# A change to a kernel

A Trainium2 kernel in Tile for eight cores. Each change is traced through the code before it is run; then its result is given, and at the end why.

## The inputs

From the reference program:

~~~python
D_MODEL = 1024
BATCH = 1
SEQ = 512
DEPTH = 2
CTX_LEN = 256
GRID_W = 64
N_EVEN = (DEPTH + 1) // 2
N_ODD = DEPTH // 2
EPS = 1e-6
RET_HEADS = 4
RET_HEAD_DIM = D_MODEL // 8
RET_W = RET_HEADS * RET_HEAD_DIM
RET_CHUNK = 128
ROPE_BASE = 10000.0
ROPE_PAIRS = (RET_HEAD_DIM // 8, 3 * RET_HEAD_DIM // 16, 3 * RET_HEAD_DIM // 16)
CONV_CH = D_MODEL // 2
CONV_K = 31
EVEN_IN = 4 * RET_W + 2 * CONV_CH
EVEN_MIX = RET_W + CONV_CH
POOL_CH = D_MODEL // 2
POOL_WINDOWS = (2, 4, 8, 16)
POOL_GROUPS = len(POOL_WINDOWS)
POOL_GC = POOL_CH // POOL_GROUPS
SG_CH = D_MODEL // 2
SG_GROUPS = 4
SG_GC = SG_CH // SG_GROUPS
SG_CHUNK = 128
ODD_IN = POOL_CH + 2 * SG_CH
ODD_MIX = POOL_CH + SG_CH
D_FF = ((8 * D_MODEL // 3 + 255) // 256) * 256
kernel_name = 'hybrid_retention_conformer_pool_gmlp_prefix_dit'
_first_inputs = setup_float32
_narrow_inputs = setup_float32
~~~

The reference program's inputs, by name, type and shape, before any split over the cores:

~~~text
x: bfloat16 [1, 512, 1024]
c: bfloat16 [1, 1024]
ctx: bfloat16 [1, 256, 1024]
c_ctx: bfloat16 [1024]
ada_w: bfloat16 [2, 1024, 6144]
ada_b: bfloat16 [2, 6144]
norm_w: bfloat16 [2, 2, 1024]
even_w_in: bfloat16 [1, 1024, 3072]
even_w_out: bfloat16 [1, 1024, 1024]
ret_decay_logit: bfloat16 [1, 2, 4]
conv_dw_w: bfloat16 [1, 31, 512]
conv_ln_w: bfloat16 [1, 512]
conv_ln_b: bfloat16 [1, 512]
odd_w_in: bfloat16 [1, 1024, 1536]
odd_w_out: bfloat16 [1, 1024, 1024]
pool_w: bfloat16 [1, 4, 128, 128]
pool_scale: bfloat16 [1, 512]
sg_ln_w: bfloat16 [1, 512]
sg_ln_b: bfloat16 [1, 512]
sg_w: bfloat16 [1, 4, 128, 128]
sg_b: bfloat16 [1, 4, 128]
ffn_w_gate: bfloat16 [2, 1024, 2816]
ffn_w_up: bfloat16 [2, 1024, 2816]
ffn_w_down: bfloat16 [2, 2816, 1024]
final_norm_w: bfloat16 [1024]
~~~

## The kernel

This version passes the check below. Parts that the changes do not touch are left out, as marked.

~~~python
import numpy as np
import ml_dtypes
import concourse.bass as bass
from concourse import mybir
BF = mybir.dt.bfloat16
F32 = mybir.dt.float32
AF = mybir.ActivationFunctionType
OP = mybir.AluOpType
G = [list(range(8))]
ALL = ("core_a", "core_b", "hbm")
EPS = 1e-6
POOL_WINDOWS = (2, 4, 8, 16)
def input_shard_spec():
    return {
        "ffn_w_gate": (None, None, ALL),
        "ffn_w_up": (None, None, ALL),
        "ffn_w_down": (None, ALL, None),
    }
def _rope_tables():
    l, lc = 512, 256
    pairs = (16, 24, 24)
    t = np.arange(l)
    xs = (np.full(l, float(lc)), (t // 64).astype(np.float64), (t % 64).astype(np.float64))
    cs = (np.arange(lc).astype(np.float64), np.zeros(lc), np.zeros(lc))
    def ang(ps):
        out = []
        for p, n in zip(ps, pairs):
            freq = 10000.0 ** (-np.arange(n) / n)
            out.append(p[:, None] * freq[None, :])
        return np.concatenate(out, axis=1)
# ... lines 31 to 35 left out
def _pool_tables():
    L = 512
    A = np.zeros((4, L, L))
# ... lines 39 to 48 left out
        g, sh = r // 2, r % 2
# ... lines 50 to 54 left out
def kernel(tc, ins, outs):
    nc = tc.nc
    V, A, GP, PE, SP = nc.vector, nc.scalar, nc.gpsimd, nc.tensor, nc.sync
# ... lines 58 to 72 left out
    ET = mybir.EngineType
# ... lines 74 to 79 left out
    ):
        cur = [P]
        def T(shape, dt, name):
            return cur[0].tile(shape, dt, name=name)
        def TP(shape, dt, name):
            return P.tile(shape, dt, name=name)
        pctr = [0]
        def PS(shape, dt=F32, b=None):
            if b is None:
                b = pctr[0] % 7
                pctr[0] += 1
            return PSP.tile(shape, dt, name="ps", tag=f"ps{b}")
        def bank(b=None):
            return PS([128, 512], b=b)
        def dep(i, on):
            tc.add_manual_dep(i.ins, on.ins.name, mybir.DependencyInfo(mybir.DependencyClass.Sync, mybir.DependencyReason.DATA), reason="dma order")
        bulk = []
        depth = [3]
        gate_on = [None]
        def bload(t, src):
            i = SP.dma_start(out=t, in_=src)
            if len(bulk) >= depth[0]:
                dep(i, bulk[-depth[0]])
            if gate_on[0] is not None:
                dep(i, gate_on[0])
                gate_on[0] = None
            bulk.append(i)
            return i
        def act(out, in_, func, **kw):
            return A.activation(out=out, in_=in_, func=func, **kw)
        def tt(out, a, b, op):
            return V.tensor_tensor(out=out, in0=a, in1=b, op=op)
        def ts(out, a, s1, op0, s2=None, op1=None):
            if op1 is None:
                return V.tensor_scalar(out=out, in0=a, scalar1=s1, scalar2=None, op0=op0)
            return V.tensor_scalar(out=out, in0=a, scalar1=s1, scalar2=s2, op0=op0, op1=op1)
        def stt(out, a, s1, b, op0, op1, **kw):
            return V.scalar_tensor_tensor(out=out, in0=a, scalar=s1, in1=b, op0=op0, op1=op1, **kw)
        LNEXP = "natural_log_exp_and_others"
# ... lines 119 to 140 left out
        ones = TP([128, 128], BF, "ones")
# ... lines 142 to 146 left out
        wbank = WPS.tile([128, 512], F32, name="wbank")
        def warm(n):
            for _ in range(n):
                PE.matmul(wbank[:], lhsT=ones[:], rhs=junk[:], start=True, stop=True)
        pid = nc.partition_id()
        hd = pid // 2
        sh = pid % 2
# ... lines 154 to 174 left out
        GP.dma_start(out=cw[0:16, 0, :], in_=cwe)
        GP.dma_start(out=cw[0:15, 1, :], in_=cwo)
        GP.dma_start(out=cw[1:16, 2, :], in_=cwo)
        GP.dma_start(out=cw[0:16, 3, :], in_=cwe)
        GP.dma_start(out=vecB[0:1, :], in_=ins["pool_scale"].rearrange("o (k p) -> (o k) p", p=128)[bass.ds(hd, 1), :])
        GP.dma_start(out=vecB[1:2, :], in_=ins["sg_ln_w"].rearrange("o (k p) -> (o k) p", p=128)[bass.ds(hd, 1), :])
        GP.dma_start(out=vecB[2:6, :], in_=adab[0][bass.ds(pid * 4 + 16, 4), :])
        GP.dma_start(out=vecB[6:12, :], in_=adab[1][bass.ds(pid * 6, 6), :])
        GP.dma_start(out=vecB[12:16, :], in_=ins["conv_ln_w"].rearrange("o (k p) -> (o k) p", p=128))
        GP.dma_start(out=vecB[16:20, :], in_=ins["conv_ln_b"].rearrange("o (k p) -> (o k) p", p=128))
        GP.dma_start(out=vecB[20:28, :], in_=ins["final_norm_w"].rearrange("(k p) -> k p", p=128))
# ... lines 186 to 194 left out
        ewo = T([128, 8, 1024], BF, "ewo")
        ada1 = TP([128, 8, 768], BF, "ada1")
# ... lines 197 to 202 left out
        def loads_tiny():
            SP.dma_start(out=sgbr[:], in_=ins["sg_b"][0][bass.ds(hd, 1), :])
            SP.dma_start(out=sglnb[:], in_=ins["sg_ln_b"][:, bass.ds(hd * 128, 128)])
            SP.dma_start(out=plw[:], in_=ins["pool_w"][0][bass.ds(hd, 1)].rearrange("o c d -> (o c) d"))
            bload(phalo[:], halo_d[bass.ds(pid, 1)].rearrange("o p t -> (o p) t"))
            bload(pown[:], own_d[bass.ds(pid, 1)].rearrange("o p b t -> (o p) b t"))
        def loads_1():
            bload(wab[:, :, 0:64], ewi[:, :, bass.ds(pid * 64 + 2048, 64)])
            bload(wab[:, :, 64:128], ewi[:, :, bass.ds(pid * 64 + 2560, 64)])
            bload(wk[:], ewi[:, :, bass.ds(hd * 128 + 512, 128)])
            bload(wq[:], ewi[:, :, bass.ds(hd * 128, 128)])
            bload(xt[:, 4:6, :], ins["ctx"][0].rearrange("(i p) d -> p i d", p=128))
            bload(wgg[:], ewi[:, :, bass.ds(hd * 128 + 1536, 128)])
            bload(wv[:], ewi[:, :, bass.ds(hd * 128 + 1024, 128)])
            bload(ktab[:], ktab_d[:])
            bload(xo[:], ins["x"][0][bass.ds(pid * 64, 64), :])
            depth[0] = 2
            for hf in range(2):
                bload(ada0b[:, 4 * hf:4 * hf + 4], adak[0][:, 4 * hf:4 * hf + 4, bass.ds(pid * 512 + 2048, 512)])
            ewok = ins["even_w_out"][0].rearrange("(k p) n -> p k n", p=128)
            for k in (4, 6, 0, 2):
                bload(ewo[:, k:k + 2, :], ewok[:, k:k + 2, :])
        def loads_1b(a, b):
            for k in range(a, b, 2):
                bload(ada1[:, k:k + 2], adak[1][:, k:k + 2, bass.ds(pid * 768, 768)])
        def load_sgw():
            SP.dma_start(out=sgw[:], in_=ins["sg_w"][0][bass.ds(hd, 1)].rearrange("o q p -> (o q) p"))
        def load_ffn(i):
            wg_ = P.tile([128, 8, 352], BF, name=f"fwg{i}", tag="fwg")
            wu_ = P.tile([128, 8, 352], BF, name=f"fwu{i}", tag="fwu")
            wd_ = P.tile([128, 3, 1024], BF, name=f"fwd{i}", tag="fwd")
            for hf in range(2):
                for w_, nm in ((wg_, "ffn_w_gate"), (wu_, "ffn_w_up")):
                    bload(w_[:, 4 * hf:4 * hf + 4], ins[nm][i].rearrange("(k p) n -> p k n", p=128)[:, 4 * hf:4 * hf + 4])
            return wg_, wu_, wd_
        def load_down(i, wd_):
            bload(wd_[:, 0:2, :], ins["ffn_w_down"][i][0:256, :].rearrange("(k p) n -> p k n", p=128))
            bload(wd_[0:96, 2, :], ins["ffn_w_down"][i][256:352, :])
        def sigm(t, w):
            act(t, t, AF.Exp, scale=-1.0)
            act(t, t, AF.Ln, bias=w)
            act(t, t, AF.Exp, scale=-1.0)
# ... lines 245 to 249 left out
        V.tensor_copy(out=cs[:], in_=cps[:])
        ts(ce[:], cs[:], -80.0, OP.max)
        act(ce[:], ce[:], AF.Exp, scale=-1.0)
        tt(i2[:], ident[:, 0:64], ident[:, 64:128], OP.add)
        ts(ce[:], ce[:], 1.0, OP.add)
        V.reciprocal(out=ce[:], in_=ce[:])
# ... lines 256 to 260 left out
        vA = TP([128, 34], F32, "vA")
# ... lines 262 to 265 left out
        def sq_act(i):
            act(sqj[:], xt[:, i, :], AF.Square, accum_out=ssq[:, i:i + 1])
        def sq_dve(i):
            stt(sqv[:], xt[:, i, :], 1.0, xt[:, i, :], OP.mult, OP.mult, accum_out=ssq[:, i:i + 1])
        def rst_of(i):
            act(rst[:, i:i + 2], ssq[:, i:i + 2], AF.Ln, scale=1.0 / 1024, bias=epst[:])
            act(rst[:, i:i + 2], rst[:, i:i + 2], AF.Exp, scale=-0.5)
        def xnorm(i):
            ts(xn[:, i, :], xt[:, i, :], rst[:, i:i + 1], OP.mult)
# ... lines 275 to 294 left out
        tt(lgo[:, 0:1], nlg[:, 0:1], basec[:], OP.mult)
        stt(lgo[:, 1:2], basec[:], 1.0, lg[:, 1:2], OP.add, OP.mult)
        stt(lgo[:, 3:4], basec[:], -511.0, nlg[:, 1:2], OP.add, OP.mult)
        act(c1[:], It[:, 256:896], AF.Exp, scale=lg[:, 0:1], bias=lgo[:, 2:3])
        V.tensor_copy(out=vA[:], in_=vAp[:])
        mps = PS([128, 2, 2], b=2)
        for j in range(2):
            for k in range(8):
                PE.matmul(mps[:, j, :], lhsT=ada0a[:, k, 128 * j:128 * j + 128], rhs=scT[:, k, :], start=(k == 0), stop=(k == 7))
        xnorm(0)
        xnorm(1)
        modAs = T([128, 2, 2], F32, "modAs")
        tt(modAs[:], mps[:], vA[:, 32:34].unsqueeze(2).to_broadcast([128, 2, 2]), OP.add)
        modA = T([128, 8, 2, 2], F32, "modA")
        loads_1()
        ffn0 = load_ffn(0)
        with tc.collective(replica_groups=G, shared_outs=[modA[:]], sems=1) as cc:
            inc = cc.remote_dma_broadcast_einops(modA[:], modAs[:], remote_sem=cc.sems[0], repeat="R p j v -> S p R j v")
            cc.wait_inc(cc.sems[0], inc, acquire=[modA[:]])
        tpb = [PS([128, 2, 512], BF, b=3 + j) for j in range(4)]
        def xT(k, i):
            PE.transpose(tpb[k // 2][:, k % 2, 128 * i:128 * i + 128], xn[:, i, 128 * k:128 * k + 128], ident)
# ... lines 317 to 322 left out
        act(c2[:], It[:, 256:896], AF.Exp, scale=nlg[:, 1:2], bias=lgo[:, 3:4])
        GP.tensor_tensor(out=Dc[:], in0=c1[:], in1=c2[:], op=OP.add)
        xnorm(2)
        xnorm(3)
# ... lines 327 to 359 left out
        def hqv(k):
            return hq[:, k, :, bass.ds(sh, 1), :].rearrange("p S o i -> p S (o i)")
        def v32(t):
            return t.rearrange("p (S i) -> p S i", i=32)
# ... lines 364 to 408 left out
        def qtv(a):
            return ktv[:, a, :, bass.ds(sh, 1), :].rearrange("p S o i -> p S (o i)")
# ... lines 411 to 422 left out
        with tc.collective(replica_groups=G, shared_outs=[crecv[:]], sems=1) as cc:
            inc = cc.remote_dma_broadcast_einops(crecv[:], csend[:].rearrange("p (S t) -> p S t", t=32), remote_sem=cc.sems[0], rearrange="R p S t -> S p R t")
            cc.wait_inc(cc.sems[0], inc, acquire=[crecv[:]])
        for k in range(8):
            if k % 2 == 0:
# ... lines 428 to 430 left out
        def dview(j):
            src, s0 = (Ds, 384 - 128 * j) if j < 4 else (Dc, 128 - 128 * (j - 4))
            return src[:, s0:s0 + 512].rearrange("p (s u) -> p s u", u=64)[:, :, 0:32]
        vsb = T([128, 6, 128], BF, "vsb")
        ssb = T([128, 6, 256], BF, "ssb")
        def vmm(hf):
            vp_ = PS([128, 3, 128], b=5 if hf == 0 else 0)
            for i in range(3):
                for k in range(8):
                    c0 = (3 * hf + i) * 128
                    PE.matmul(vp_[:, i, :], lhsT=hT[:, k, c0:c0 + 128], rhs=wv[:, k, :], start=(k == 0), stop=(k == 7))
            return vp_
        def score(jj, b):
            sp_ = PS([128, 2, 256], b=b)
            for u in range(2):
                j = 2 * jj + u
                PE.matmul(sp_[:, u, :], lhsT=kro[:, 128 * j:128 * j + 128], rhs=qro[:], start=True, stop=True)
            return sp_
        def smul(jj, sp_):
            for u in range(2):
                j = 2 * jj + u
                tt(v32(ssb[:, j, :]), v32(sp_[:, u, :]), dview(j), OP.mult)
# ... lines 453 to 468 left out
        act(cmu[:], cst[:], AF.Copy, scale=1.0 / 512)
        tt(kro[:, 512:768], kro[:, 512:768], krs[:, 512:768], OP.add)
        vp1 = vmm(1)
        FB = [(0, 128), (128, 128), (256, 96)]
        def ffn_bias(l, wts, Bv):
            wg_, wu_, wd_ = wts
            bb = T([128, 8], BF, f"bb{l}")
            bs = TP([128, 6], F32, f"bs{l}")
            def prep():
                V.tensor_copy(out=bb[:], in_=Bv)
            def run():
                bps = PS([128, 6], b=2)
                for f, (f0, fn) in enumerate(FB):
                    for u, w in enumerate((wg_, wu_)):
                        for k in range(8):
                            PE.matmul(bps[0:fn, 2 * f + u:2 * f + u + 1], lhsT=w[:, k, f0:f0 + fn], rhs=bb[:, k:k + 1], start=(k == 0), stop=(k == 7))
                def fin():
                    V.tensor_copy(out=bs[:, 0:4], in_=bps[:, 0:4])
                    V.tensor_copy(out=bs[0:96, 4:6], in_=bps[0:96, 4:6])
                return fin
            return bs, prep, run
        cce = T([128, 8, 32], F32, "cce")
        tt(cce[:], crecv[:], cmu[:].unsqueeze(1).to_broadcast([128, 8, 32]), OP.subtract)
        csq = T([128, 8, 32], BF, "csq")
        act(csq[:], cce[:], AF.Square)
# ... lines 494 to 504 left out
        vB = TP([128, 28], F32, "vB")
        def mods_mm(name, w, nb, p_, ks, open_=False):
            for k in ks:
                for j in range(nb):
                    PE.matmul(p_[:, j:j + 1], lhsT=w[:, k, 128 * j:128 * j + 128], rhs=scT[:, k, 0:1], start=(k == 0 and j == 0), stop=(k == 7 and j == nb - 1), skip_group_check=True)
        def mods_add(name, p_, nb, vrow):
            s_ = T([128, nb], F32, name + "s")
            tt(s_[:], p_[:], vB[:, vrow:vrow + nb], OP.add)
            return s_
        def mods_ag(name, s_, nb):
            d_ = TP([128, 8, nb], F32, name)
            with tc.collective(replica_groups=G, shared_outs=[d_[:]], sems=1) as cc:
                inc = cc.remote_dma_broadcast_einops(d_[:], s_[:], remote_sem=cc.sems[0], repeat="R p j -> S p R j")
                cc.wait_inc(cc.sems[0], inc, acquire=[d_[:]])
            return d_[:].rearrange("p r j -> p (r j)")
        smul(2, s2_)
# ... lines 521 to 532 left out
        mB = mods_ag("modB", sB, 4)
# ... lines 534 to 539 left out
        for c in (0, 1):
            ts(csc[:, c, :], cpk[:, c, :], vB[:, 12 + c:13 + c], OP.mult, vB[:, 16 + c:17 + c], OP.add)
        y2 = PS([128, 256], b=1)
        PE.matmul(y2[:], lhsT=ones[:], rhs=ysq[:], start=True, stop=True)
        yg = T([128, 256], F32, "yg")
        tt(yg[:], yps[:], gsl[:], OP.mult)
        ts(csg[:], csc[:], -40.0, OP.max)
        yr = T([128, 256], F32, "yr")
        act(yr[:], y2[:], AF.Ln, scale=1.0 / 128, bias=epst[:])
        act(csg[:], csg[:], AF.Exp, scale=-1.0)
        act(yr[:], yr[:], AF.Exp, scale=-0.5)
        rsend = T([128, 8, 32], BF, "rsend")
        ri = tt(rsend[:].rearrange("p S i -> p (S i)"), yg[:], yr[:], OP.mult)
        gate_on[0] = ri
        loads_1b(0, 6)
        def proj_first(w, rhs, ks, bks):
            ops_ = [PS([128, 4, 64], b=b) for b in bks]
            for n, k in enumerate(ks):
                for d in range(8):
                    PE.matmul(ops_[d // 4][:, d % 4, :], lhsT=w[:, k, 128 * d:128 * d + 128], rhs=rhs[:, k, :], start=(n == 0 and d % 4 == 0), stop=False, skip_group_check=True)
            return ops_
        mixT = T([128, 8, 64], BF, "mixT")
        rrecv = T([128, 8, 32], BF, "rrecv")
        with tc.collective(replica_groups=G, shared_outs=[rrecv[:]], sems=1) as cc:
            inc = cc.remote_dma_broadcast_einops(rrecv[:], rsend[:], remote_sem=cc.sems[0], rearrange="R p S t -> S p R t")
            cc.wait_inc(cc.sems[0], inc, acquire=[rrecv[:]])
        rrv = rrecv[:].rearrange("p (h s) i -> p h (s i)", s=2)
        act(csg[:], csg[:], AF.Ln, bias=onet[:])
        act(csg[:], csg[:], AF.Exp, scale=-1.0)
        tt(mixT[:, 4:8, :], csc[:], csg[:], OP.mult)
        xops = PS([128, 8, 64], BF, b=3)
        for k in range(8):
            PE.transpose(xops[:, k, :], xo[:, 128 * k:128 * k + 128], ident[0:64, 0:64])
        bs0, prep0, run0 = ffn_bias(0, ffn0, mB[:, 8:16])
        prep0()
        warm(2)
        x0 = TP([128, 8, 64], F32, "x0")
        act(x0[:], xops[:], AF.Copy)
        ops0 = proj_first(ewo, mixT, (4, 5, 6, 7), (0, 1))
        V.tensor_copy(out=mixT[:, 0:4, :], in_=rrv)
        def scale_vec(name, sc, nw):
            a = T([128, 8], F32, name)
            ts(a[:], sc, 1.0, OP.add)
            tt(a[:], a[:], nw, OP.mult)
            return a
        def bc(v, n, w=64):
            return v.unsqueeze(2).to_broadcast([128, n, w])
        def norm_begin(name, b):
            return PS([128, 65], b=b), P.tile([128, 8, 64], BF, name=name + "sq", tag="nsq")
        def norm_mm(st):
            for k in range(8):
                PE.matmul(st[0][:, 0:64], lhsT=ones[:], rhs=st[1][:, k, :], start=(k == 0), stop=(k == 7))
        def proj_second(name, ops_, w, rhs, ks, gate, xin, Av, b):
            x1 = TP([128, 8, 64], F32, name)
            xA = P.tile([128, 8, 64], BF, name=name + "A", tag="xA")
            st = norm_begin(name, b)
            for hh in range(2):
                for d in range(4 * hh, 4 * hh + 4):
                    for n, k in enumerate(ks):
                        PE.matmul(ops_[hh][:, d % 4, :], lhsT=w[:, k, 128 * d:128 * d + 128], rhs=rhs[:, k, :], start=False, stop=(n == 3 and d % 4 == 3), skip_group_check=True)
            for a, b in ((0, 2), (2, 8)):
                for d in range(a, b):
                    stt(x1[:, d, :], ops_[d // 4][:, d % 4, :], gate[:, d:d + 1], xin[:, d, :], OP.mult, OP.add)
                tt(xA[:, a:b, :], x1[:, a:b, :], bc(Av[:, a:b], b - a), OP.mult)
                act(st[1][:, a:b, :], x1[:, a:b, :], AF.Square)
            return x1, xA, st
        def ffn(l, hall, rall, bs, gate, wts, early, mid, inner, iouts, nsem):
            wg_, wu_, wd_ = wts
            rv = rall[:].rearrange("p r t -> p (r t)")
            if early is not None:
                early()
            warm(1)
            banks = [[bank(2 * f + u) for u in range(2)] for f in range(3)]
            for q, (ka, kb) in enumerate(((0, 2), (2, 4), (4, 8))):
                if q == 2 and mid is not None:
                    mid()
                for f, (f0, fn) in enumerate(FB):
                    for u, w in enumerate((wg_, wu_)):
                        for k in range(ka, kb):
                            PE.matmul(banks[f][u][0:fn, :], lhsT=w[:, k, f0:f0 + fn], rhs=hall[:, k].rearrange("p r t -> p (r t)"), start=(k == 0), stop=(k == 7))
            hid = cur[0].tile([128, 3, 512], BF, name=f"hid{l}", tag="hid")
            sl = cur[0].tile([128, 3, 512], BF, name=f"sl{l}", tag="sl")
            g1 = cur[0].tile([128, 3, 512], F32, name=f"g1{l}", tag="g1")
            u1 = cur[0].tile([128, 3, 512], F32, name=f"u1{l}", tag="u1")
            for f, (f0, fn) in enumerate(FB):
                tt(g1[0:fn, f, :], banks[f][0][0:fn, :], rv[0:fn], OP.mult)
                act(sl[0:fn, f, :], g1[0:fn, f, :], AF.Silu, bias=bs[0:fn, 2 * f:2 * f + 1])
                tt(u1[0:fn, f, :], banks[f][1][0:fn, :], rv[0:fn], OP.mult)
                stt(hid[0:fn, f, :], u1[0:fn, f, :], bs[0:fn, 2 * f + 1:2 * f + 2], sl[0:fn, f, :], OP.add, OP.mult)
            A.preload_act_table_set(LNEXP)
            rss = cur[0].tile([128, 8, 512], BF, name=f"rss{l}", tag="rss")
            PIECES = [(0, 2), (2, 4), (4, 6), (6, 7), (7, 8)]
            rsr = [cur[0].tile([128, 8, b - a, 64], BF, name=f"rsr{l}_{a}", tag=f"rsr{a}") for a, b in PIECES]
            dn = {}
            def d01(ds_):
                for d in ds_:
                    dn[d] = bank(d if d < 6 else d - 6)
                    for f in range(2):
                        PE.matmul(dn[d][:], lhsT=wd_[:, f, 128 * d:128 * d + 128], rhs=hid[:, f, :], start=(f == 0), stop=False)
            d01(range(0, 4))
            with tc.collective(replica_groups=G, shared_outs=[r[:] for r in rsr] + iouts, sems=5 + nsem) as cc:
                for pc, (a, b) in enumerate(PIECES):
                    if pc > 1:
                        d01(range(a, b))
                    for d in range(a, b):
                        PE.matmul(dn[d][:], lhsT=wd_[0:96, 2, 128 * d:128 * d + 128], rhs=hid[0:96, 2, :], start=False, stop=True)
                    if b - a == 2:
                        act(rss[:, a, :], dn[a][:], AF.Copy, scale=gate[:, a:a + 1])
                        li = ts(rss[:, a + 1, :], dn[a + 1][:], gate[:, a + 1:a + 2], OP.mult)
                    elif a % 2 == 0:
                        act(rss[:, a, :], dn[a][:], AF.Copy, scale=gate[:, a:a + 1])
                    else:
                        li = ts(rss[:, a, :], dn[a][:], gate[:, a:a + 1], OP.mult)
                    inc = cc.remote_dma_broadcast_einops(rsr[pc][:], rss[:, a:b].rearrange("p d (S t) -> p d S t", t=64), remote_sem=cc.sems[pc], rearrange="R p d S t -> S p R d t")
                    cc.wait_inc(cc.sems[pc], inc, acquire=[rsr[pc][:]])
                inner(cc, PIECES, rsr, li)
        A01 = scale_vec("A01", mB[:, 16:24], vA[:, 8:16])
        x1, xA, st = proj_second("x1", ops0, ewo, mixT, (0, 1, 2, 3), mB[:, 0:8], x0, A01, 6)
        hall0 = TP([128, 8, 8, 64], BF, "hall")
        rall0 = TP([128, 8, 64], F32, "rall")
        rs0 = TP([128, 64], F32, "rs")
        def entry(xA, st, hall, rall, rs):
            warm(2)
            norm_mm(st)
            act(rs[:], st[0][:, 0:64], AF.Ln, scale=1.0 / 1024, bias=epst[:])
            ri_ = act(rs[:], rs[:], AF.Exp, scale=-0.5)
            A.preload_act_table_set("silu_and_others")
            with tc.collective(replica_groups=G, shared_outs=[hall[:], rall[:]], sems=3) as cc:
                for q, (a, b) in enumerate(((0, 2), (2, 8))):
                    inc = cc.remote_dma_broadcast_einops(hall[:, a:b], xA[:, a:b, :], remote_sem=cc.sems[q], repeat="R p k t -> S p k R t")
                    cc.wait_inc(cc.sems[q], inc, acquire=[hall[:, a:b]])
                inc = cc.remote_dma_broadcast_einops(rall[:], rs[:], remote_sem=cc.sems[2], repeat="R p t -> S p R t")
                cc.wait_inc(cc.sems[2], inc, acquire=[rall[:]])
            return ri_
        ri_ = entry(xA, st, hall0, rall0, rs0)
        fin0 = run0()
        pC = PS([128, 6], b=6)
        fin0()
        epool.__exit__(None, None, None)
        lpool = tc.sbuf_pool(name="late", bufs=1, reuse_waits="tile")
        cur[0] = lpool.__enter__()
        owi = T([128, 8, 3, 128], BF, "owi")
        owo = T([128, 8, 1024], BF, "owo")
        owik = ins["odd_w_in"][0].rearrange("(k p) n -> p k n", p=128)
        owok = ins["odd_w_out"][0].rearrange("(k p) n -> p k n", p=128)
        def loads_2():
            for j, jj in enumerate((0, 2, 1)):
                bload(owi[:, :, j, :], owik[:, :, bass.ds(hd * 128 + 512 * jj, 128)])
        def loads_3():
            for k in (0, 2, 4, 6):
                bload(owo[:, k:k + 2, :], owok[:, k:k + 2, :])
        bbm = T([128, 8], BF, "bbm")
        bbw = T([128, 8, 128], BF, "bbw")
        A10 = T([128, 8], F32, "A10")
        A11 = T([128, 8], F32, "A11")
        x1A = T([128, 8, 64], F32, "x1A")
        mC = TP([128, 8, 6], F32, "modC")[:].rearrange("p r j -> p (r j)")
        wT = TP([128, 128], BF, "wT")
        mixs = TP([128, 2, 8, 64], BF, "mixs")
        GP.memset(mixs[:], 0.0)
        def mid0():
            mods_mm("modC", ada1, 6, pC, range(0, 8))
            sC = mods_add("modC", pC, 6, 6)
            mCt = mC.rearrange("p (r j) -> p r j", j=6)
            with tc.collective(replica_groups=G, shared_outs=[mCt], sems=1) as cc:
                inc = cc.remote_dma_broadcast_einops(mCt, sC[:], remote_sem=cc.sems[0], repeat="R p j -> S p R j")
                cc.wait_inc(cc.sems[0], inc, acquire=[mCt])
            GP.tensor_copy(out=bbm[:], in_=mC[:, 0:8])
            GP.tensor_copy(out=bbw[:], in_=mC[:, 0:8].unsqueeze(2).to_broadcast([128, 8, 128]))
            for a_, i_, v_ in ((A10, 8, 16), (A11, 32, 24)):
                GP.tensor_scalar(out=a_[:], in0=mC[:, i_:i_ + 8], scalar1=1.0, scalar2=None, op0=OP.add)
                GP.tensor_tensor(out=a_[:], in0=a_[:], in1=vA[:, v_:v_ + 8], op=OP.mult)
            GP.tensor_tensor(out=x1A[:], in0=x1[:], in1=bc(A10, 8), op=OP.mult)
        gate_on[0] = ri_
        depth[0] = 3
        loads_1b(6, 8)
        load_down(0, ffn0[2])
        load_sgw()
        loads_2()
        loads_tiny()
        loads_3()
        x2 = TP([128, 8, 64], F32, "x2")
        h1 = P.tile([128, 8, 64], BF, name="h1", tag="xA")
        nsq2 = T([128, 8, 2, 64], BF, "nsq2")
        rsx = T([128, 65], F32, "rsx")
        rsl = T([128, 65], F32, "rsl")
        rsall = T([128, 8, 65], F32, "rsall")
        bib = T([128, 257], F32, "bib")
        rws = T([1, 128], BF, "rws")
        tm = {}
        uw = T([128, 2, 128], F32, "uw")
        utt = T([128, 2, 128], F32, "utt")
        vst = T([128, 8, 2, 6], F32, "vst")
        rmix = T([128, 2, 8, 64], BF, "rmix")
        mix1 = T([128, 8, 64], BF, "mix1")
        rsT = T([128, 3], F32, "rsT")
        vt = T([128, 2, 128], F32, "vt")
# ... lines 737 to 741 left out
        uT = T([128, 2, 128], F32, "uT")
# ... lines 743 to 745 left out
        vc = T([128, 2, 128], BF, "vc")
        fout = {}
        def inner0(cc, PCS, rsr, li):
            st = PS([128, 65], b=6)
            pre = PS([128, 512], b=5)
            sem = 5
            wtp = PS([128, 128], BF, b=2)
            for pc, (a, b) in enumerate(PCS):
                sb_ = PS([128, b - a, 64], b=(3, 4, 0, 1, 3)[pc])
                for r in range(8):
                    PE.matmul(sb_[:], lhsT=ident, rhs=rsr[pc][:, r], start=(r == 0), stop=(r == 7))
                if pc == 2:
                    for k in range(4):
                        PE.matmul(pre[:, 0:256], lhsT=bbw[:, k, :], rhs=owi[:, k, 0:2, :], start=(k == 0), stop=False)
                if pc == 4:
                    for k in range(4, 8):
                        PE.matmul(pre[:, 0:256], lhsT=bbw[:, k, :], rhs=owi[:, k, 0:2, :], start=False, stop=(k == 7))
                    for k in range(8):
                        PE.matmul(pre[:, 256:257], lhsT=owi[:, k, 2, :], rhs=bbm[:, k:k + 1], start=(k == 0), stop=(k == 7))
                    PE.matmul(pre[0:1, 384:512], lhsT=ones[:, 0:1], rhs=wT[:], start=True, stop=True)
                if pc == 0:
                    PE.transpose(wtp[:], sgw[:], ident)
                for d in range(a, b):
                    stt(h1[:, d, :], sb_[:, d - a, :], A10[:, d:d + 1], x1A[:, d, :], OP.mult, OP.add)
                inc = cc.remote_dma_broadcast_einops(hall0[:, a:b], h1[:, a:b, :], remote_sem=cc.sems[sem], repeat="R p k t -> S p k R t")
                cc.wait_inc(cc.sems[sem], inc, acquire=[hall0[:, a:b]])
                sem += 1
                tt(x2[:, a:b, :], sb_[:], x1[:, a:b, :], OP.add)
                act(nsq2[:, a:b], x2[:, a:b, :].unsqueeze(2).to_broadcast([128, b - a, 2, 64]), AF.Square)
                if pc == 0:
                    act(wT[:], wtp[:], AF.Copy)
            tm["t"] = PS([128, 256], b=0), PS([128, 256], b=1)
            tm["u"] = PS([128, 256], b=4)
            tm["h"] = PS([128, 128], b=3)
            tok = hall0[:].rearrange("p k r t -> p k (r t)")
            def inp(pc):
                a, b = PCS[pc]
                for k in range(a, b):
                    f, l_ = (k == 0), (k == 7)
                    for blk in range(2):
                        PE.matmul(tm["t"][blk][:], lhsT=tok[:, k, bass.ds(sh * 256 + 128 * blk, 128)], rhs=owi[:, k, 0:2, :], start=f, stop=l_)
                    PE.matmul(tm["u"][:], lhsT=owi[:, k, 2, :], rhs=tok[:, k, bass.ds(sh * 256, 256)], start=f, stop=l_)
                    PE.matmul(tm["h"][:], lhsT=tok[:, k, bass.ds(256 - sh * 128, 128)], rhs=owi[:, k, 0, :], start=f, stop=l_)
# ... lines 789 to 798 left out
            inc = cc.remote_dma_broadcast_einops(rsall[:], rsx[:], remote_sem=cc.sems[sem], repeat="R p f -> S p R f")
            cc.wait_inc(cc.sems[sem], inc, acquire=[rsall[:]])
            sem += 1
            for pc in range(5):
# ... lines 803 to 807 left out
            def rst_copy(c, n, b0):
                for e in range(2):
                    V.tensor_copy(out=rsT[64 * e:64 * e + 64, c:c + n], in_=rsv[64 * e:64 * e + 64, bass.ds(b0, n), e])
            rst_copy(0, 2, sh * 2)
            for b in range(2):
                stt(vt[:, b, :], tm["t"][b][:, 128:256], rsT[:, b:b + 1], bib[:, 128:256], OP.mult, OP.add)
            for b in range(2):
                act(vg[:, b, :], vt[:, b, :], AF.Gelu)
            tt(us[:].rearrange("p (r t) -> p r t", t=64), tm["u"][:].rearrange("p (r t) -> p r t", t=64), rsall[:, bass.ds(sh * 4, 4), 0:64], OP.mult)
            act(uT[:].rearrange("p b t -> p (b t)"), us[:], AF.Gelu, bias=bib[:, 256:257])
            for b in range(2):
                bi_ = V.bn_stats(out=bst[:, b, :], in_=vg[:, b, :])
            inc = cc.remote_dma_broadcast_einops(vst[:], bst[:], remote_sem=cc.sems[sem], repeat="R p b c -> S p R b c")
            cc.wait_inc(cc.sems[sem], inc, acquire=[vst[:]])
            sem += 1
            gate_on[0] = bi_
            fout["f"] = load_ffn(1)
            for b in range(2):
                stt(pcs[:, b, :], tm["t"][b][:, 0:128], rsT[:, b:b + 1], bib[:, 0:128], OP.mult, OP.add)
            rst_copy(2, 1, 2 - sh)
            stt(pch[:], tm["h"][:], rsT[:, 2:3], bib[:, 0:128], OP.mult, OP.add)
            warm(4)
            mp = PS([128, 256], b=5)
            PE.matmul(mp[:], lhsT=pcs[:, 0, :], rhs=pown[:, 0, :], start=True, stop=False)
            PE.matmul(mp[:], lhsT=pcs[:, 1, :], rhs=pown[:, 1, :], start=False, stop=False)
            PE.matmul(mp[:], lhsT=pch[:], rhs=phalo[:], start=False, stop=True)
            A.preload_act_table_set(LNEXP)
            tt(utt[:], uT[:], tps[:].unsqueeze(1).to_broadcast([128, 2, 128]), OP.mult)
            ts(uw[:], uT[:], vB[:, 1:2], OP.mult)
            vsv = vst[:].rearrange("p (g s) b c -> p s g b c", s=2)
            for b in range(2):
                V.bn_aggr(out=bag[:, b, :], in_=vsv[:, bass.ds(sh, 1), :, b, :].rearrange("p o g c -> p (o g) c"))
            act(vrs[:], bag[:, :, 1], AF.Ln, bias=epst[:])
            act(vrs[:], vrs[:], AF.Exp, scale=-0.5)
            V.tensor_copy(out=ms[:], in_=mp[:])
            pp2 = PS([128, 256], b=3)
            PE.matmul(pp2[:], lhsT=plw[:], rhs=ms[:], start=True, stop=True)
            for b in range(2):
                ts(vc[:, b, :], vg[:, b, :], bag[:, b, 0:1], OP.subtract, vrs[:, b:b + 1], OP.mult)
            act(mixs[:, 0, bass.ds(sh * 4, 4), :], pp2[:].rearrange("p (r t) -> p r t", t=64), AF.Copy, scale=vB[:, 0:1])
            inc = cc.remote_dma_broadcast_einops(rmix[:, 0], mixs[:, 0], remote_sem=cc.sems[sem], rearrange="R p S t -> S p R t")
            cc.wait_inc(cc.sems[sem], inc, acquire=[rmix[:, 0]])
            sem += 1
            warm(4)
            gp_ = PS([128, 2, 128], b=4)
            for b in range(2):
                PE.matmul(gp_[:, b, :], lhsT=vc[:, b, :], rhs=wT[:], start=True, stop=True)
            tt(uw[:], gp_[:], uw[:], OP.mult)
            tt(mixs[:, 1, bass.ds(sh * 4, 4), :], uw[:].rearrange("p b (e t) -> p (b e) t", t=64), utt[:].rearrange("p b (e t) -> p (b e) t", t=64), OP.add)
            inc = cc.remote_dma_broadcast_einops(rmix[:, 1], mixs[:, 1], remote_sem=cc.sems[sem], rearrange="R p S t -> S p R t")
            cc.wait_inc(cc.sems[sem], inc, acquire=[rmix[:, 1]])
            rmv = rmix[:].rearrange("p j (g s) t -> p j g s t", s=2)
            V.tensor_copy(out=mix1[:, 0:4, :], in_=rmv[:, 0, :, bass.ds(ph, 1), :].rearrange("p g o t -> p g (o t)"))
            warm(4)
            fout["o"] = proj_first(owo, mix1, (0, 1, 2, 3), (0, 1))
            V.tensor_copy(out=mix1[:, 4:8, :], in_=rmv[:, 1, :, bass.ds(ph, 1), :].rearrange("p g o t -> p g (o t)"))
        ffn(0, hall0, rall0, bs0, mB[:, 24:32], ffn0, None, mid0, inner0, [hall0[:], rsall[:], vst[:], rmix[:]], 9)
        ffn1 = fout["f"]
        ops1 = fout["o"]
        bs1, prep1, run1 = ffn_bias(1, ffn1, mC[:, 24:32])
        prep1()
        x3, xA, st = proj_second("x3", ops1, owo, mix1, (4, 5, 6, 7), mC[:, 16:24], x2, A11, 6)
        fwv = T([128, 8], F32, "fwv")
        def early1():
            V.tensor_copy(out=fwv[:], in_=vB[:, 20:28])
        gate_on[0] = entry(xA, st, hall0, rall0, rs0)
        load_down(1, ffn1[2])
        run1()()
        x4 = T([128, 8, 64], F32, "x4")
        yw = T([128, 8, 64], BF, "yw")
        sq4 = T([128, 8, 64], BF, "sq4")
        ys = T([64, 2, 512], BF, "ys")
        yall = T([64, 2, 8, 512], BF, "yall")
        def inner1(cc, PCS, rsr, li):
            rst4 = PS([64, 1], b=6)
            ytp = [PS([64, 512], BF, b=b) for b in (4, 5)]
            def ysum(pc):
                a, b = PCS[pc]
                sb_ = PS([128, b - a, 64], b=(2, 3)[pc % 2])
                for r in range(8):
                    PE.matmul(sb_[:], lhsT=ident, rhs=rsr[pc][:, r], start=(r == 0), stop=(r == 7))
                tt(x4[:, a:b, :], sb_[:], x3[:, a:b, :], OP.add)
                act(sq4[:, a:b, :], x4[:, a:b, :], AF.Square)
                tt(yw[:, a:b, :], x4[:, a:b, :], bc(fwv[:, a:b], b - a), OP.mult)
            def ytr(pc):
                a, b = PCS[pc]
                for d in range(a, b):
                    PE.matmul(rst4[:], lhsT=sq4[:, d, :], rhs=ones[:, 0:1], start=(d == 0), stop=(d == 7))
                for d in range(a, b):
                    PE.transpose(ytp[d // 4][:, 128 * (d % 4):128 * (d % 4) + 128], yw[:, d, :], ident)
# ... lines 898 to 909 left out
            act(fr[:], fr[:], AF.Exp, scale=-0.5)
            act(ys[:, 0, :], ytp[0][:], AF.Copy, scale=fr[:])
            ts(ys[:, 1, :], ytp[1][:], fr[:], OP.mult)
            for q in range(2):
                inc = cc.remote_dma_broadcast_einops(yall[:, q], ys[:, q, :], remote_sem=cc.sems[5 + q], repeat="R p f -> S p R f")
                cc.wait_inc(cc.sems[5 + q], inc, acquire=[yall[:, q]])
        ffn(1, hall0, rall0, bs1, mC[:, 40:48], ffn1, early1, None, inner1, [yall[:]], 2)
        for q in range(2):
            SP.dma_start(out=out[0].rearrange("(r p) d -> p r d", p=64)[:, :, 512 * q:512 * q + 512], in_=yall[:, q])
        lpool.__exit__(None, None, None)
~~~

## The check

Each version is built for the chip and then run in the instruction-level simulator with its race detector on. The run must end, and the outputs must be finite and agree with the reference within bounds. A version can fail by a data race, a semaphore race, a deadlock, NaN or inf, wrong values, a read of memory that it has not written, or a refusal by the build. The simulator fills memory that was never written with NaN and refuses most reads of bytes that still belong to an earlier tile. Tile gives a tile its slot at its first write; tiles of one tag take their slots in the order in which the code first writes them, while other ready work may be reordered; a deadlock over slots is found when the kernel is built. The race detector takes semaphore waits and drains, with what follows from them, as order. Queue order serves between TensorE's matmuls and transposes, except in the row-tile case below; on another engine it does not order a compute instruction's write after an earlier compute instruction's read, whatever the distance. It also counts as data races, when nothing orders them, two engines on one PSUM bank and 32-partition quadrant, reads included; two matmuls from different row tiles of one tiling mode into one bank and quadrant; and two Pool instructions in which different Q7 cores both read or both write the same 16 partitions, the cores being counted from each operand's start partition. A wait on an engine's compute instruction covers its earlier compute instructions. Most reads of SBUF or PSUM bytes last written under another tensor's name are refused, padding included.

## Change 1, to the kernel above

~~~diff
--- before.py
+++ after.py
@@ -227,14 +227,14 @@
                 bload(ada1[:, k:k + 2], adak[1][:, k:k + 2, bass.ds(pid * 768, 768)])
         def load_sgw():
             SP.dma_start(out=sgw[:], in_=ins["sg_w"][0][bass.ds(hd, 1)].rearrange("o q p -> (o q) p"))
-        def load_ffn(i):
+        def alloc_ffn(i):
             wg_ = P.tile([128, 8, 352], BF, name=f"fwg{i}", tag="fwg")
             wu_ = P.tile([128, 8, 352], BF, name=f"fwu{i}", tag="fwu")
             wd_ = P.tile([128, 3, 1024], BF, name=f"fwd{i}", tag="fwd")
-            for hf in range(2):
-                for w_, nm in ((wg_, "ffn_w_gate"), (wu_, "ffn_w_up")):
-                    bload(w_[:, 4 * hf:4 * hf + 4], ins[nm][i].rearrange("(k p) n -> p k n", p=128)[:, 4 * hf:4 * hf + 4])
             return wg_, wu_, wd_
+        def load_ffn(i, wts, hf):
+            for w_, nm in zip(wts, ("ffn_w_gate", "ffn_w_up")):
+                bload(w_[:, 4 * hf:4 * hf + 4], ins[nm][i].rearrange("(k p) n -> p k n", p=128)[:, 4 * hf:4 * hf + 4])
         def load_down(i, wd_):
             bload(wd_[:, 0:2, :], ins["ffn_w_down"][i][0:256, :].rearrange("(k p) n -> p k n", p=128))
             bload(wd_[0:96, 2, :], ins["ffn_w_down"][i][256:352, :])
@@ -307,7 +307,7 @@
         tt(modAs[:], mps[:], vA[:, 32:34].unsqueeze(2).to_broadcast([128, 2, 2]), OP.add)
         modA = T([128, 8, 2, 2], F32, "modA")
         loads_1()
-        ffn0 = load_ffn(0)
+        loads_1b(0, 8)
         with tc.collective(replica_groups=G, shared_outs=[modA[:]], sems=1) as cc:
             inc = cc.remote_dma_broadcast_einops(modA[:], modAs[:], remote_sem=cc.sems[0], repeat="R p j v -> S p R j v")
             cc.wait_inc(cc.sems[0], inc, acquire=[modA[:]])
@@ -477,7 +477,7 @@
             def prep():
                 V.tensor_copy(out=bb[:], in_=Bv)
             def run():
-                bps = PS([128, 6], b=2)
+                bps = PS([128, 6], b=6)
                 for f, (f0, fn) in enumerate(FB):
                     for u, w in enumerate((wg_, wu_)):
                         for k in range(8):
@@ -551,7 +551,8 @@
         rsend = T([128, 8, 32], BF, "rsend")
         ri = tt(rsend[:].rearrange("p S i -> p (S i)"), yg[:], yr[:], OP.mult)
         gate_on[0] = ri
-        loads_1b(0, 6)
+        ffn0 = alloc_ffn(0)
+        load_ffn(0, ffn0, 0)
         def proj_first(w, rhs, ks, bks):
             ops_ = [PS([128, 4, 64], b=b) for b in bks]
             for n, k in enumerate(ks):
@@ -572,6 +573,8 @@
             PE.transpose(xops[:, k, :], xo[:, 128 * k:128 * k + 128], ident[0:64, 0:64])
         bs0, prep0, run0 = ffn_bias(0, ffn0, mB[:, 8:16])
         prep0()
+        pC = PS([128, 6], b=5)
+        mods_mm("modC", ada1, 6, pC, range(0, 6))
         warm(2)
         x0 = TP([128, 8, 64], F32, "x0")
         act(x0[:], xops[:], AF.Copy)
@@ -600,9 +603,9 @@
             for a, b in ((0, 2), (2, 8)):
                 for d in range(a, b):
                     stt(x1[:, d, :], ops_[d // 4][:, d % 4, :], gate[:, d:d + 1], xin[:, d, :], OP.mult, OP.add)
-                tt(xA[:, a:b, :], x1[:, a:b, :], bc(Av[:, a:b], b - a), OP.mult)
+                xi = tt(xA[:, a:b, :], x1[:, a:b, :], bc(Av[:, a:b], b - a), OP.mult)
                 act(st[1][:, a:b, :], x1[:, a:b, :], AF.Square)
-            return x1, xA, st
+            return x1, xA, st, xi
         def ffn(l, hall, rall, bs, gate, wts, early, mid, inner, iouts, nsem):
             wg_, wu_, wd_ = wts
             rv = rall[:].rearrange("p r t -> p (r t)")
@@ -612,11 +615,12 @@
             banks = [[bank(2 * f + u) for u in range(2)] for f in range(3)]
             for q, (ka, kb) in enumerate(((0, 2), (2, 4), (4, 8))):
                 if q == 2 and mid is not None:
-                    mid()
+                    fin = mid()
                 for f, (f0, fn) in enumerate(FB):
                     for u, w in enumerate((wg_, wu_)):
                         for k in range(ka, kb):
                             PE.matmul(banks[f][u][0:fn, :], lhsT=w[:, k, f0:f0 + fn], rhs=hall[:, k].rearrange("p r t -> p (r t)"), start=(k == 0), stop=(k == 7))
+            fin()
             hid = cur[0].tile([128, 3, 512], BF, name=f"hid{l}", tag="hid")
             sl = cur[0].tile([128, 3, 512], BF, name=f"sl{l}", tag="sl")
             g1 = cur[0].tile([128, 3, 512], F32, name=f"g1{l}", tag="g1")
@@ -654,7 +658,7 @@
                     cc.wait_inc(cc.sems[pc], inc, acquire=[rsr[pc][:]])
                 inner(cc, PIECES, rsr, li)
         A01 = scale_vec("A01", mB[:, 16:24], vA[:, 8:16])
-        x1, xA, st = proj_second("x1", ops0, ewo, mixT, (0, 1, 2, 3), mB[:, 0:8], x0, A01, 6)
+        x1, xA, st, xi = proj_second("x1", ops0, ewo, mixT, (0, 1, 2, 3), mB[:, 0:8], x0, A01, 6)
         hall0 = TP([128, 8, 8, 64], BF, "hall")
         rall0 = TP([128, 8, 64], F32, "rall")
         rs0 = TP([128, 64], F32, "rs")
@@ -672,9 +676,9 @@
                 cc.wait_inc(cc.sems[2], inc, acquire=[rall[:]])
             return ri_
         ri_ = entry(xA, st, hall0, rall0, rs0)
-        fin0 = run0()
-        pC = PS([128, 6], b=6)
-        fin0()
+        mods_mm("modC", ada1, 6, pC, range(6, 8))
+        sC = mods_add("modC", pC, 6, 6)
+        mC = mods_ag("modC", sC, 6)
         epool.__exit__(None, None, None)
         lpool = tc.sbuf_pool(name="late", bufs=1, reuse_waits="tile")
         cur[0] = lpool.__enter__()
@@ -689,35 +693,31 @@
             for k in (0, 2, 4, 6):
                 bload(owo[:, k:k + 2, :], owok[:, k:k + 2, :])
         bbm = T([128, 8], BF, "bbm")
-        bbw = T([128, 8, 128], BF, "bbw")
+        bp = T([128, 8, 384], F32, "bp")
+        bp16 = T([128, 384], BF, "bp16")
         A10 = T([128, 8], F32, "A10")
         A11 = T([128, 8], F32, "A11")
         x1A = T([128, 8, 64], F32, "x1A")
-        mC = TP([128, 8, 6], F32, "modC")[:].rearrange("p r j -> p (r j)")
         wT = TP([128, 128], BF, "wT")
         mixs = TP([128, 2, 8, 64], BF, "mixs")
         GP.memset(mixs[:], 0.0)
-        def mid0():
-            mods_mm("modC", ada1, 6, pC, range(0, 8))
-            sC = mods_add("modC", pC, 6, 6)
-            mCt = mC.rearrange("p (r j) -> p r j", j=6)
-            with tc.collective(replica_groups=G, shared_outs=[mCt], sems=1) as cc:
-                inc = cc.remote_dma_broadcast_einops(mCt, sC[:], remote_sem=cc.sems[0], repeat="R p j -> S p R j")
-                cc.wait_inc(cc.sems[0], inc, acquire=[mCt])
-            GP.tensor_copy(out=bbm[:], in_=mC[:, 0:8])
-            GP.tensor_copy(out=bbw[:], in_=mC[:, 0:8].unsqueeze(2).to_broadcast([128, 8, 128]))
-            for a_, i_, v_ in ((A10, 8, 16), (A11, 32, 24)):
-                GP.tensor_scalar(out=a_[:], in0=mC[:, i_:i_ + 8], scalar1=1.0, scalar2=None, op0=OP.add)
-                GP.tensor_tensor(out=a_[:], in0=a_[:], in1=vA[:, v_:v_ + 8], op=OP.mult)
-            GP.tensor_tensor(out=x1A[:], in0=x1[:], in1=bc(A10, 8), op=OP.mult)
-        gate_on[0] = ri_
+        for a_, i_, v_ in ((A10, 8, 16), (A11, 32, 24)):
+            GP.tensor_scalar(out=a_[:], in0=mC[:, i_:i_ + 8], scalar1=1.0, scalar2=None, op0=OP.add)
+            GP.tensor_tensor(out=a_[:], in0=a_[:], in1=vA[:, v_:v_ + 8], op=OP.mult)
+        GP.tensor_tensor(out=x1A[:], in0=x1[:], in1=bc(A10, 8), op=OP.mult)
+        gate_on[0] = xi
+        load_ffn(0, ffn0, 1)
         depth[0] = 3
-        loads_1b(6, 8)
+        loads_2()
         load_down(0, ffn0[2])
         load_sgw()
-        loads_2()
         loads_tiny()
         loads_3()
+        wv_ = owi[:].rearrange("p k j f -> p k (j f)")
+        GP.tensor_tensor(out=bp[:], in0=wv_, in1=mC[:, 0:8].unsqueeze(2).to_broadcast([128, 8, 384]), op=OP.mult)
+        GP.tensor_tensor(out=bp[:, 0:4], in0=bp[:, 0:4], in1=bp[:, 4:8], op=OP.add)
+        GP.tensor_tensor(out=bp[:, 0:2], in0=bp[:, 0:2], in1=bp[:, 2:4], op=OP.add)
+        GP.tensor_tensor(out=bp16[:], in0=bp[:, 0], in1=bp[:, 1], op=OP.add)
         x2 = TP([128, 8, 64], F32, "x2")
         h1 = P.tile([128, 8, 64], BF, name="h1", tag="xA")
         nsq2 = T([128, 8, 2, 64], BF, "nsq2")
@@ -755,13 +755,8 @@
                 for r in range(8):
                     PE.matmul(sb_[:], lhsT=ident, rhs=rsr[pc][:, r], start=(r == 0), stop=(r == 7))
                 if pc == 2:
-                    for k in range(4):
-                        PE.matmul(pre[:, 0:256], lhsT=bbw[:, k, :], rhs=owi[:, k, 0:2, :], start=(k == 0), stop=False)
-                if pc == 4:
-                    for k in range(4, 8):
-                        PE.matmul(pre[:, 0:256], lhsT=bbw[:, k, :], rhs=owi[:, k, 0:2, :], start=False, stop=(k == 7))
-                    for k in range(8):
-                        PE.matmul(pre[:, 256:257], lhsT=owi[:, k, 2, :], rhs=bbm[:, k:k + 1], start=(k == 0), stop=(k == 7))
+                    PE.matmul(pre[:, 0:256], lhsT=ones[:], rhs=bp16[:, 0:256], start=True, stop=True)
+                    PE.matmul(pre[:, 256:257], lhsT=bp16[:, 256:384], rhs=ones[:, 0:1], start=True, stop=True)
                     PE.matmul(pre[0:1, 384:512], lhsT=ones[:, 0:1], rhs=wT[:], start=True, stop=True)
                 if pc == 0:
                     PE.transpose(wtp[:], sgw[:], ident)
@@ -821,7 +816,8 @@
             cc.wait_inc(cc.sems[sem], inc, acquire=[vst[:]])
             sem += 1
             gate_on[0] = bi_
-            fout["f"] = load_ffn(1)
+            fout["f"] = alloc_ffn(1)
+            load_ffn(1, fout["f"], 0)
             for b in range(2):
                 stt(pcs[:, b, :], tm["t"][b][:, 0:128], rsT[:, b:b + 1], bib[:, 0:128], OP.mult, OP.add)
             rst_copy(2, 1, 2 - sh)
@@ -832,47 +828,47 @@
             PE.matmul(mp[:], lhsT=pcs[:, 1, :], rhs=pown[:, 1, :], start=False, stop=False)
             PE.matmul(mp[:], lhsT=pch[:], rhs=phalo[:], start=False, stop=True)
             A.preload_act_table_set(LNEXP)
-            tt(utt[:], uT[:], tps[:].unsqueeze(1).to_broadcast([128, 2, 128]), OP.mult)
-            ts(uw[:], uT[:], vB[:, 1:2], OP.mult)
             vsv = vst[:].rearrange("p (g s) b c -> p s g b c", s=2)
             for b in range(2):
                 V.bn_aggr(out=bag[:, b, :], in_=vsv[:, bass.ds(sh, 1), :, b, :].rearrange("p o g c -> p (o g) c"))
             act(vrs[:], bag[:, :, 1], AF.Ln, bias=epst[:])
             act(vrs[:], vrs[:], AF.Exp, scale=-0.5)
             V.tensor_copy(out=ms[:], in_=mp[:])
+            tt(utt[:], uT[:], tps[:].unsqueeze(1).to_broadcast([128, 2, 128]), OP.mult)
             pp2 = PS([128, 256], b=3)
             PE.matmul(pp2[:], lhsT=plw[:], rhs=ms[:], start=True, stop=True)
             for b in range(2):
                 ts(vc[:, b, :], vg[:, b, :], bag[:, b, 0:1], OP.subtract, vrs[:, b:b + 1], OP.mult)
+            ts(uw[:], uT[:], vB[:, 1:2], OP.mult)
             act(mixs[:, 0, bass.ds(sh * 4, 4), :], pp2[:].rearrange("p (r t) -> p r t", t=64), AF.Copy, scale=vB[:, 0:1])
             inc = cc.remote_dma_broadcast_einops(rmix[:, 0], mixs[:, 0], remote_sem=cc.sems[sem], rearrange="R p S t -> S p R t")
             cc.wait_inc(cc.sems[sem], inc, acquire=[rmix[:, 0]])
             sem += 1
-            warm(4)
+            warm(2)
             gp_ = PS([128, 2, 128], b=4)
             for b in range(2):
                 PE.matmul(gp_[:, b, :], lhsT=vc[:, b, :], rhs=wT[:], start=True, stop=True)
             tt(uw[:], gp_[:], uw[:], OP.mult)
-            tt(mixs[:, 1, bass.ds(sh * 4, 4), :], uw[:].rearrange("p b (e t) -> p (b e) t", t=64), utt[:].rearrange("p b (e t) -> p (b e) t", t=64), OP.add)
+            gate_on[0] = tt(mixs[:, 1, bass.ds(sh * 4, 4), :], uw[:].rearrange("p b (e t) -> p (b e) t", t=64), utt[:].rearrange("p b (e t) -> p (b e) t", t=64), OP.add)
             inc = cc.remote_dma_broadcast_einops(rmix[:, 1], mixs[:, 1], remote_sem=cc.sems[sem], rearrange="R p S t -> S p R t")
             cc.wait_inc(cc.sems[sem], inc, acquire=[rmix[:, 1]])
+            load_ffn(1, fout["f"], 1)
             rmv = rmix[:].rearrange("p j (g s) t -> p j g s t", s=2)
             V.tensor_copy(out=mix1[:, 0:4, :], in_=rmv[:, 0, :, bass.ds(ph, 1), :].rearrange("p g o t -> p g (o t)"))
             warm(4)
             fout["o"] = proj_first(owo, mix1, (0, 1, 2, 3), (0, 1))
             V.tensor_copy(out=mix1[:, 4:8, :], in_=rmv[:, 1, :, bass.ds(ph, 1), :].rearrange("p g o t -> p g (o t)"))
-        ffn(0, hall0, rall0, bs0, mB[:, 24:32], ffn0, None, mid0, inner0, [hall0[:], rsall[:], vst[:], rmix[:]], 9)
+        ffn(0, hall0, rall0, bs0, mB[:, 24:32], ffn0, None, run0, inner0, [hall0[:], rsall[:], vst[:], rmix[:]], 9)
         ffn1 = fout["f"]
         ops1 = fout["o"]
         bs1, prep1, run1 = ffn_bias(1, ffn1, mC[:, 24:32])
         prep1()
-        x3, xA, st = proj_second("x3", ops1, owo, mix1, (4, 5, 6, 7), mC[:, 16:24], x2, A11, 6)
+        x3, xA, st, xi = proj_second("x3", ops1, owo, mix1, (4, 5, 6, 7), mC[:, 16:24], x2, A11, 6)
         fwv = T([128, 8], F32, "fwv")
         def early1():
             V.tensor_copy(out=fwv[:], in_=vB[:, 20:28])
         gate_on[0] = entry(xA, st, hall0, rall0, rs0)
         load_down(1, ffn1[2])
-        run1()()
         x4 = T([128, 8, 64], F32, "x4")
         yw = T([128, 8, 64], BF, "yw")
         sq4 = T([128, 8, 64], BF, "sq4")
@@ -913,7 +909,7 @@
             for q in range(2):
                 inc = cc.remote_dma_broadcast_einops(yall[:, q], ys[:, q, :], remote_sem=cc.sems[5 + q], repeat="R p f -> S p R f")
                 cc.wait_inc(cc.sems[5 + q], inc, acquire=[yall[:, q]])
-        ffn(1, hall0, rall0, bs1, mC[:, 40:48], ffn1, early1, None, inner1, [yall[:]], 2)
+        ffn(1, hall0, rall0, bs1, mC[:, 40:48], ffn1, early1, run1, inner1, [yall[:]], 2)
         for q in range(2):
             SP.dma_start(out=out[0].rearrange("(r p) d -> p r d", p=64)[:, :, 512 * q:512 * q + 512], in_=yall[:, q])
         lpool.__exit__(None, None, None)
~~~

### Trace

1. The diff, hunk by hunk.
- `load_ffn` splits into `alloc_ffn` (tags fwg, fwu, fwd) and a half loader taking `hf`.
- After `loads_1()`, `loads_1b(0, 8)` replaces the FFN load, so all of `ada1` comes early.
- `bps` moves from bank 2 to bank 6.
- After `ri`, `alloc_ffn(0)` and half 0 replace `loads_1b(0, 6)`.
- `pC` moves to bank 5, with k 0 to 5 after `prep0()`.
- `proj_second` also returns `xi`.
- `ffn` does `fin = mid()` at q == 2 and `fin()` after the q loop.
- After `entry`, `run0`/`fin0` go; k 6 and 7 of `pC`, `sC` and the mC gather come before `epool.__exit__`.
- `bbw` and `mid0` go; `bp` (12288 bytes) and `bp16` (768 bytes) come, built by Pool from `owi` and `mC`.
- `loads_2` moves forward, and half 1 of FFN 0 is gated on `xi`.
- In `inner0`, `pre` takes three single matmuls at pc == 2.
- FFN 1 halves load separately; `utt` and `uw` move; `warm(4)` becomes `warm(2)`.
- Both `ffn` calls pass `run0` or `run1` as `mid`.

2. Half loading. For hf = 0, `zip(wts, ("ffn_w_gate", "ffn_w_up"))` stops after two, giving `w_[:, 0:4]` of wg and wu; hf = 1 fills 4:8. Together they cover all eight k. In `ffn`, q = 0 reads k 0,1, q = 1 reads 2,3, and q = 2 reads 4 to 7. Half 1 of FFN 0 is issued before the `ffn(0, ...)` call and half 1 of FFN 1 inside `inner0`, so Tile sees each write before its read. The fwg1 slot follows the last FFN 0 reads, including those of `run0`, all traced before `alloc_ffn(1)`'s first load. Each half load's gate is consumed by the next `bload`: `ri`, `xi`, `bi_`, then the `mixs` add. None of these depends on the load it gates.

3. Does `pC` in bank 5 lose its partial sum? Its first matmul, k = 0 and j = 0, has start=True; k = 1 to 7 accumulate and only k = 7, j = 5 stops. Between the two parts come `x0`, `ops0` in banks 0 and 1, `st` in bank 6 and warm matmuls in `wbank`. No printed line uses bank 5 there. The Trainium skill's PSUM page says that `first_mm` clears bits over the whole bank on the written quadrants, so a foreign start in bank 5 could hurt, and there is none. `mods_add` reads `pC` before `bank(5)` is written in `ffn`. The sum survives.

4. Bank 6. `st[0]` is written by `norm_mm` and read by the Ln in `entry`; only then does `run0` write `bps`. Its six columns are summed one after another, k = 0 to 7, so a later start clears bits of finished columns only, leaving their data. `fin()` reads `bps` into `bs` before any Silu reads `bs`; rows 96:128 of columns 4 and 5 are not used, since `fn` is 96. `inner0`'s `st` and `inner1`'s `rst4` come later in the same tag. `ffn(1)` follows the same path with `run1`. `fin` is defined in both calls.

5. The `pre` arithmetic. `wv_` flattens owi's j and f into 384 columns; `bp` is [128, 8, 384] F32 in SBUF, legal for Pool. The folds add k 4:8 onto 0:4, then 2:4 onto 0:2, then 0 and 1 into `bp16`. `ones` as lhsT sums over partitions into all 128 rows of columns 0:256, as `bbw` did. `bp16[:, 256:384]` against one ones column gives 128 sums in column 256, matching `owi[:, k, 2, :]`. Three starts in one bank touch separate columns with nothing left accumulating. `wT` is written by ScalarE at pc == 0 and read at pc == 2. The in-place Pool folds keep every partition with its own core. The result is correct apart from a bf16 rounding.

6. `mC` under its new path: `mods_ag` makes the persistent tile through `TP` and gathers sC [128, 6] before any Pool reader. `sC` comes from `T`, but its reader, the gather, is traced before `epool.__exit__`. No later line names `sC`. `ada1` is a `TP` tile, loaded k 0 to 7 before both `mods_mm` parts. `bbm` is left with no access.

7. The moved bias matmuls need each operand's lifetime. `run` reads `rhs=bb[:, k:k + 1]`, and the tile is `bb = T([128, 8], BF, f"bb{l}")`, whereas `bs = TP(...)`. `T` is `cur[0].tile(...)`. `ffn_bias(0, ...)` is called beside `xops`, before `epool.__exit__(None, None, None)` and before `cur[0] = lpool.__enter__()`. The line that set `cur[0]` to `epool` is left out, but the exit of `epool` just before `cur[0]` is replaced indicates that bb0 is an early-pool tile. `prep0()` writes it there.

8. Is bb0 still live when it is read? Before the change, `fin0 = run0()` stood above `epool.__exit__`, so all 48 matmuls read bb0 inside its pool. Now `run0` is the `mid` of `ffn(0, ...)`, called at q == 2, long after the exit. First trip: f = 0, u = 0, k = 0 reads `bb[:, 0:1]`; last: f = 2, u = 1, k = 7 reads `bb[:, 7:8]`. Between exit and first trip the code writes late-pool tiles: `owi` (6144 bytes), `A10`, `A11`, `x1A` (2048), `owo` (16384), `bp` (12288), `bp16`. The late pool opens where the early one closed, with `reuse_waits="tile"`.

9. Does anything guard that read? A wait of a late tile on old accessors would cover `prep0`'s write, traced earlier; the run0 reads are traced after the late writes, so as reads they can only follow, finding bytes under another name. For bb0 to survive, its 16 bytes must fall outside what those late tiles occupy, or the builder must hold the release until these later reads. Neither follows from a printed line. For l = 1 the question does not arise: bb1 is made after `cur[0]` is `lpool`, and `run1` runs before `lpool.__exit__`.

10. Moved late code: `ts(uw...)` still precedes `tt(uw[:], gp_[:], uw[:], OP.mult)`, and `utt` precedes the `mixs` add. The multiply has one PSUM input, which VectorE allows. Pool's wait for `owi` rests on SP loads gated by `xi`, which needs nothing from that Pool work, so no cycle appears there.

11. Weighing: PSUM banks, sums, gates and halves hold. The one fault is bb0, read by `run0` after its pool closed and late tiles were written into the freed space. The forecast is a refused read of bytes that belong to another tile. A build refusal of a tile used after its pool closed is the nearest alternative; survival would need the bytes to be untouched.

Verdict before the run: it reads memory that it has not written, or goes out of bounds (chance of passing: 20 in 100).

### Result

The version passed the check.

## Why change 1 passed

A near version was refused by the build:

~~~text
ValueError: I-890: Engine Pool is invalid for TensorScalarPtr instruction. Must be DVE. A scalar_tensor_tensor runs only on the Vector engine (DVE), and the compiler refuses the program. Use nc.vector.scalar_tensor_tensor
~~~

From that version to this one:

~~~diff
--- before.py
+++ after.py
@@ -694,5 +694,5 @@
                 bload(owo[:, k:k + 2, :], owok[:, k:k + 2, :])
         bbm = T([128, 8], BF, "bbm")
-        bp = T([128, 384], F32, "bp")
+        bp = T([128, 8, 384], F32, "bp")
         bp16 = T([128, 384], BF, "bp16")
         A10 = T([128, 8], F32, "A10")
@@ -709,13 +709,14 @@
         load_ffn(0, ffn0, 1)
         depth[0] = 3
+        loads_2()
         load_down(0, ffn0[2])
         load_sgw()
-        loads_2()
         loads_tiny()
         loads_3()
-        wk_ = [owi[:, k].rearrange("p j f -> p (j f)") for k in range(8)]
-        GP.tensor_scalar(out=bp[:], in0=wk_[0], scalar1=mC[:, 0:1], scalar2=None, op0=OP.mult)
-        for k in range(1, 8):
-            GP.scalar_tensor_tensor(out=bp[:] if k < 7 else bp16[:], in0=wk_[k], scalar=mC[:, k:k + 1], in1=bp[:], op0=OP.mult, op1=OP.add)
+        wv_ = owi[:].rearrange("p k j f -> p k (j f)")
+        GP.tensor_tensor(out=bp[:], in0=wv_, in1=mC[:, 0:8].unsqueeze(2).to_broadcast([128, 8, 384]), op=OP.mult)
+        GP.tensor_tensor(out=bp[:, 0:4], in0=bp[:, 0:4], in1=bp[:, 4:8], op=OP.add)
+        GP.tensor_tensor(out=bp[:, 0:2], in0=bp[:, 0:2], in1=bp[:, 2:4], op=OP.add)
+        GP.tensor_tensor(out=bp16[:], in0=bp[:, 0], in1=bp[:, 1], op=OP.add)
         x2 = TP([128, 8, 64], F32, "x2")
         h1 = P.tile([128, 8, 64], BF, name="h1", tag="xA")
~~~

The near version was refused because `GP.scalar_tensor_tensor(...)` asked Pool for an instruction that, by the message, runs only on the Vector engine. This version builds the same weighted sum over k with four `GP.tensor_tensor` calls: one multiply by the broadcast `mC[:, 0:8]`, then folds of 4, 2 and 1. `bp` grows to [128, 8, 384] F32, 12288 bytes per partition, all in SBUF, so Pool needs no PSUM. The GPSIMD page describes an elementwise `TENSOR_TENSOR` on that engine.

The easiest other place to break was `bb`. `bb = T([128, 8], BF, f"bb{l}")` is filled by `prep0()` before `epool.__exit__`, yet `run0` reads it inside `ffn(0, ...)`, after late tiles exist. The run shows no late tile had taken those bytes when the matmuls read them. Likely the late pool, opened with `reuse_waits="tile"`, frees bytes tile by tile, after each old tile's last accessor; Tile's notes say a release depends on all accessors and that scheduling comes on leaving the TileContext. How the late pool treats a reader traced after the exit is not printed in the kernel.

Half loads, `pC` in bank 5 and `bps` in bank 6 hold as the trace found.

On a chip. No chip run of this version is shown, and a pass in the simulator leaves that open.

The trace in hindsight. Steps 9 and 11 went wrong; steps 7 and 8 give the order in the text correctly. Step 9 held that the `run0` reads, being traced after the late writes, "can only follow, finding bytes under another name", and step 11 made that the forecast by saying that "late tiles were written into the freed space". Assumed without checking: that `epool.__exit__` frees bytes at its place in the Python text. Step 9 itself said a release held until later reads would save bb0 and that neither outcome followed from a printed line, so the verdict outran the evidence. Tile's description, a release per tile depending on all accessors, with scheduling at the end, and the printed `reuse_waits="tile"` pointed to the saving case, though they do not prove it.

Step 5 rightly found `bp` legal for Pool and the sum right. Step 10's order for `owi` also held. Step 6's remark that `bbm` is never accessed is correct and harmless. The bank steps 3 and 4 stand.

To carry over. When a read moves past a Tile pool's exit, check whether release follows the tile's accessors before calling the bytes lost; when a weighted sum moves to Pool, check each opcode, since `scalar_tensor_tensor` is refused there while `tensor_tensor` builds.
